# A change to a kernel

A Trainium2 kernel in Tile for eight cores. Each change is traced through the code before it is run; then its result is given, and at the end why.

## The inputs

From the reference program:

~~~python
D_MODEL = 2048
BATCH = 1
SEQ = 256
DEPTH = 2
N_MIXERS = 2
EPS = 1e-6
CHUNK = 128
GMLP_WIDTH = D_MODEL
GMLP_GROUP = 128
GMLP_GROUPS = GMLP_WIDTH // GMLP_GROUP
HEAD_DIM = 128
HEADS_PER_GROUP = D_MODEL // 256
DILATION_CONFIGS = ((128, 1), (512, 4), (2048, 16))
N_DIL = len(DILATION_CONFIGS)
ATTN_WIDTH = HEADS_PER_GROUP * HEAD_DIM
QKV_WIDTH = 3 * N_DIL * ATTN_WIDTH
ROT_DIM = HEAD_DIM // 4
ROPE_THETA = 500000.0
FFN_DIM = 5632
CONV_WIDTH = 3
kernel_name = "hybrid_gmlp_dilated_attn_convffn"
_drawn_inputs = setup_float32
def setup_float32(seed: int = 0) -> dict:
    key = jax.random.key(0)
    ks = jax.random.split(key, 24)
    n_a = (DEPTH + 1) // 2
    n_b = DEPTH // 2
    f32 = jnp.float32
    def dense(k, shape, fan_in):
        return jax.random.normal(k, shape, f32) * (fan_in ** -0.5)
    def gain(k, shape):
        return 1.0 + 0.02 * jax.random.normal(k, shape, f32)
    return {
        "x": jax.random.normal(ks[0], (BATCH, SEQ, D_MODEL), f32),
        "a_ln": gain(ks[1], (n_a, D_MODEL)),
        "a_w_in": dense(ks[2], (n_a, D_MODEL, 2 * GMLP_WIDTH), D_MODEL),
        "a_sgu_ln_g": gain(ks[3], (n_a, GMLP_WIDTH)),
        "a_sgu_ln_b": 0.02 * jax.random.normal(ks[4], (n_a, GMLP_WIDTH), f32),
        "a_w_s": dense(ks[5], (n_a, GMLP_GROUPS, CHUNK, CHUNK), CHUNK),
        "a_b_s": gain(ks[6], (n_a, GMLP_GROUPS, CHUNK)),
        "a_w_out": dense(ks[7], (n_a, GMLP_WIDTH, D_MODEL), GMLP_WIDTH),
        "b_ln": gain(ks[8], (n_b, D_MODEL)),
        "b_w_qkv": dense(ks[9], (n_b, D_MODEL, QKV_WIDTH), D_MODEL),
        "b_w_o": dense(ks[10], (n_b, ATTN_WIDTH, D_MODEL), ATTN_WIDTH),
        "ffn_ln": gain(ks[11], (DEPTH, D_MODEL)),
        "ffn_w_gate": dense(ks[12], (DEPTH, D_MODEL, FFN_DIM), D_MODEL),
        "ffn_w_up": dense(ks[13], (DEPTH, D_MODEL, FFN_DIM), D_MODEL),
        "ffn_conv_w": dense(ks[14], (DEPTH, CONV_WIDTH, FFN_DIM), CONV_WIDTH),
        "ffn_conv_b": 0.02 * jax.random.normal(ks[15], (DEPTH, FFN_DIM), f32),
        "ffn_w_down": dense(ks[16], (DEPTH, FFN_DIM, D_MODEL), FFN_DIM),
        "final_ln": gain(ks[17], (D_MODEL,)),
    }
def setup_float32(seed=0):
    import zlib
    import numpy as np
    out = dict(_drawn_inputs(seed))
    spreads = {}
    factors = {'a_ln': 3.035,
     'a_sgu_ln_g': 7.091,
     'a_sgu_ln_b': 6.998,
     'a_b_s': 4.583,
     'b_ln': 8.0,
     'ffn_ln': 3.277,
     'ffn_conv_b': 4.669,
     'final_ln': 2.82}
    for name, (base, spread) in spreads.items():
        noise = np.random.default_rng([zlib.crc32(name.encode()), seed]).standard_normal(out[name].shape)
        drawn = base * np.exp(spread * noise) if base else spread * noise
        out[name] = __import__('jax').numpy.asarray(drawn.astype(out[name].dtype))
    for name, factor in factors.items():
        out[name] = (out[name] * factor).astype(out[name].dtype)
    return out
def setup_inputs():
    return {k: jnp.asarray(v).astype(jnp.bfloat16) for k, v in setup_float32(0).items()}
~~~

## The kernel

This version passes the check below. Parts that the changes do not touch are left out, as marked.

~~~python
import heapq
import numpy as np
import ml_dtypes
import concourse.bass as bass
from concourse import mybir
BF = mybir.dt.bfloat16
FH = mybir.dt.float16
F32 = mybir.dt.float32
ALU = mybir.AluOpType
ACT = mybir.ActivationFunctionType
AX = mybir.AxisListType
G8 = [list(range(8))]
ALL = ("core_a", "core_b", "hbm")
NEG = -1.0e30
def input_shard_spec():
    return {
        "a_sgu_ln_g": (None, ALL),
        "a_sgu_ln_b": (None, ALL),
        "a_w_s": (None, ALL, None, None),
        "a_b_s": (None, ALL, None),
        "a_w_out": (None, None, ALL),
        "b_ln": (None, ALL),
# ... lines 23 to 55 left out
    def __init__(self):
        self.clk = 0.0
        self.q = []
        self.n = 0
        self.busy = False
    def push(self, t, gen):
        self.n += 1
        heapq.heappush(self.q, (t, self.n, gen))
    def step(self, t, gen):
        self.busy = True
        d = next(gen, None)
        self.busy = False
        if d is not None:
            self.push(t + d, gen)
    def run_due(self):
        while self.q and self.q[0][0] <= self.clk:
            t, _, gen = heapq.heappop(self.q)
            self.step(t, gen)
    def adv(self, dt):
        self.clk += dt
        if not self.busy:
            self.run_due()
    def until(self, t):
        while self.q and self.q[0][0] <= t:
            self.clk = max(self.clk, self.q[0][0])
            t0, _, gen = heapq.heappop(self.q)
            self.step(t0, gen)
        self.clk = max(self.clk, t)
    def need(self, cond):
        while not cond():
            t, _, gen = heapq.heappop(self.q)
            self.clk = max(self.clk, t)
            self.step(t, gen)
    def drain(self):
        while self.q:
            t, _, gen = heapq.heappop(self.q)
            self.clk = max(self.clk, t)
            self.step(t, gen)
def kernel(tc, ins, outs):
# ... lines 95 to 103 left out
    with ExitStack() as es:
        P = es.enter_context(tc.sbuf_pool(name="main", bufs=1))
        T2 = es.enter_context(tc.sbuf_pool(name="t2", bufs=2))
        PS = es.enter_context(tc.psum_pool(name="ps", bufs=6))
        PQ = es.enter_context(tc.psum_pool(name="pq", bufs=2))
        ET = mybir.EngineType
        es.enter_context(tc.manual_schedule(engines={ET.PE, ET.DVE, ET.Activation, ET.SP}))
        S = Sched()
        QD = 3.6
        LAT = [4.2]
        def mm(o, l, r, start, stop, cols, skip=True):
            nc.tensor.matmul(o, l, r, start=start, stop=stop, skip_group_check=skip)
            S.adv(cols * 0.000513)
        def spawn(gen):
            S.push(S.clk, gen)
            if not S.busy:
                S.run_due()
        xt = P.tile([128, 3, 2048], BF, name="xt", tag="wq")
        xo = P.tile([128, 2, 256], BF, name="xo", tag="xo")
        cb = P.tile([128, 1184], BF, name="cbt")
        alr = P.tile([16, 128], BF, name="alr")
        prm = P.tile([13, 704], BF, name="prm", tag="prm")
        bsB = P.tile([128, 2, 128], BF, name="bsB")
        ws = P.tile([128, 2, 128], BF, name="ws")
        gf = P.tile([128, 256], BF, name="gf")
        cs = P.tile([32, 512], FH, name="cst")
# ... lines 130 to 132 left out
        cm = P.tile([16, 512], BF, name="cmt")
# ... lines 134 to 136 left out
        idh = P.tile([128, 160], FH, name="idh")
        identh = idh[:, 0:128]
        cf = P.tile([128, 2, 128], F32, name="cft")
        identf = cf[:, 0, :]
        blk8 = cf[:, 1, :]
        flight = []
        def wload(out_ap, in_ap, depth=3):
            d = nc.sync.dma_start(out=out_ap, in_=in_ap)
            if len(flight) >= depth:
                tc.add_manual_dep(d.ins, flight[-depth].ins.name,
                                  mybir.DependencyInfo(mybir.DependencyClass.Sync, mybir.DependencyReason.DATA),
                                  reason="load pacing")
            flight.append(d)
        wA = P.tile([128, 12288], BF, name="wA", tag="wA")
# ... lines 151 to 156 left out
        def act_params():
            nc.scalar.dma_start(out=ws[:], in_=ins["a_w_s"][0].rearrange("g t s -> t g s"))
            nc.scalar.dma_start(out=bsB[:], in_=ins["a_b_s"][0, :, :].partition_broadcast(128))
            nc.scalar.dma_start(out=prm[0:6, :], in_=ins["ffn_conv_w"][:, :, :].rearrange("l w c -> (l w) c"))
            nc.scalar.dma_start(out=prm[6:8, :], in_=ins["ffn_conv_b"][:, :])
# ... lines 162 to 170 left out
        def load_gu(l, views, order, depth=3):
            for j, c in order:
                    wv, k0 = views[c]
                    nm = ("ffn_w_gate", "ffn_w_up")[j]
                    wload(wv[:, k0:k0 + 2, j, :],
                          ins[nm][l, c * 256:(c + 1) * 256, :].rearrange("(k p) n -> p k n", p=128), depth=depth)
        def load_d(l, wv):
            for c in (0, 1, 2, 5, 3, 4):
                if c == 5:
                    for r0, c0 in ((64, 0), (0, 1024)):
                        wload(wv[r0:r0 + 64, 5, 0:1024], ins["ffn_w_down"][l, 640:704, c0:c0 + 1024],
                              depth=4)
                else:
                    for j in range(2):
                        wload(wv[:, c, j * 1024:(j + 1) * 1024],
                              ins["ffn_w_down"][l, c * 128:(c + 1) * 128, j * 1024:(j + 1) * 1024],
                              depth=3 if l else 6 if c > 2 else 4)
        wG = P.tile([128, 16 * 1408], BF, name="wG", tag="wG")
# ... lines 189 to 191 left out
        wDt = P.tile([128, 6 * 2048], BF, name="wDt", tag="wD")
# ... lines 193 to 195 left out
        wq = P.tile([128, 16, 9, 128], BF, name="wq", tag="wq")
# ... lines 197 to 201 left out
        wo = P.tile([128, 8, 256], BF, name="wo")
# ... lines 203 to 205 left out
        wA2 = P.tile([128, 12288], BF, name="wA2", tag="wA")
        gu1a = wA2[:, 0:8 * 1408].rearrange("p (k two n) -> p k two n", two=2, n=704)
        wD2 = P.tile([128, 6 * 2048], BF, name="wD2", tag="wD")
# ... lines 209 to 213 left out
        wG2 = P.tile([128, 16 * 1408], BF, name="wG2", tag="wG")
        wd1 = wG2[:, 0:6 * 2048].rearrange("p (k n) -> p k n", n=2048)
        load_d(1, wd1)
        warm = P.tile([128, 1], F32, name="warm")
        nc.vector.memset(warm[:], 0.0)
        nc.scalar.activation(warm[:], warm[:], ACT.Gelu_apprx_tanh)
        onesf = P.tile([128, 128], F32, name="onesf")
        nc.vector.memset(onesf[:], 1.0)
        onesb128 = P.tile([128, 128], BF, name="onesb128")
        nc.vector.memset(onesb128[:], 1.0)
        neghalf = P.tile([128, 1], F32, name="neghalf")
        nc.vector.memset(neghalf[:], -0.5)
        meanb = P.tile([128, 1], BF, name="meanb")
# ... lines 227 to 229 left out
        nc.gpsimd.tensor_copy(blk8, cb[:, 928:1056])
        def rank_gather(stream, recv, send, repeat="R p f -> S p R f"):
            with tc.collective(replica_groups=G8, shared_outs=[recv], sems=1, stream=stream) as cc:
                inc = cc.remote_dma_broadcast_einops(recv, send, remote_sem=cc.sems[0], repeat=repeat)
                cc.wait_inc(cc.sems[0], inc, acquire=[recv])
        def rank_a2a(stream, recv, send, pat):
            with tc.collective(replica_groups=G8, shared_outs=[recv], sems=1, stream=stream) as cc:
                inc = cc.remote_dma_broadcast_einops(recv, send, remote_sem=cc.sems[0], rearrange=pat)
                cc.wait_inc(cc.sems[0], inc, acquire=[recv])
        def rsq(out_ap, in_ap):
            nc.gpsimd.tensor_tensor(out_ap, in_ap, neghalf[:], ALU.pow)
        def p2(name):
            return T2.tile([128, 8, 128], FH, name=name, tag="p2", bufs=6)
        hT = [P.tile([128, 2, 128], F32, name=f"hT{h}") for h in range(2)]
        act = [P.tile([128, 6, 128], FH, name=f"act{h}") for h in range(2)]
        class Cur:
            def __init__(self):
                self.g = [None, None]
                self.gT = [0.0, 0.0]
                self.sq = [None, None]
                self.rs = self.rB = None
        cur = [Cur(), Cur()]
        prT = P.tile([128, 6, 16], F32, name="prT")
        wsT = P.tile([128, 2, 128], BF, name="wsT")
        E = P.tile([128, 2, 128], F32, name="E")
        def pc(row, c=0):
            return prT[:, c, row:row + 1]
        KORD = [(2 * (k % 8) + k // 8) for k in range(16)]
        def kt(C, i):
            t = i // 8
            if i % 8 == 0:
                S.need(lambda: C.g[t] is not None)
                if not S.busy:
                    S.until(C.gT[t])
            return C.g[t][:, i % 8, :]
        def bcr(C, n):
            S.need(lambda: C.rB is not None)
            return C.rB[:].unsqueeze(1).to_broadcast([128, n, 128])
        def ag_piece(C, h, t, src):
            g = p2("gat")
            rank_gather(f"d{h}{t}", g[:], src)
            C.g[t] = g
            C.gT[t] = S.clk + LAT[0]
        def stats_tail(C, rs, slack=0.0):
            rsq(rs[:], rs[:])
            yield 0.9
            dg = T2.tile([128, 128], F32, name="dg", tag="f512", bufs=2)
            nc.vector.tensor_scalar(dg[:], identf, rs[:], None, ALU.mult)
            C.rs = rs
            yield 0.7 + slack
            pb = PQ.tile([128, 128], F32, name="pb", tag="pq")
            mm(pb[:], onesf[:], dg[:], True, True, 400)
            rB = T2.tile([128, 128], F32, name="rB", tag="rB", bufs=3)
            nc.scalar.copy(rB[:], pb[:])
            C.rB = rB
        def send_first(C, h, gcol):
            sn = T2.tile([128, 128], FH, name="snd", tag="snd", bufs=8)
            nc.scalar.activation(sn[:], hT[h][:, 0, :], ACT.Copy, scale=gcol)
            ag_piece(C, h, 0, sn[:])
            sq = T2.tile([128, 128], BF, name="sq", tag="snd", bufs=8)
            nc.scalar.activation(sq[:], hT[h][:, 0, :], ACT.Square)
            C.sq[0] = sq
        def send_second(C, h, gcol, slack=0.0):
            sq = T2.tile([128, 128], BF, name="sq", tag="snd", bufs=8)
            nc.scalar.activation(sq[:], hT[h][:, 1, :], ACT.Square)
            sn = T2.tile([128, 65], F32, name="snx", tag="snx", bufs=2)
            nc.scalar.activation(sn[:, 0:64].bitcast(FH), hT[h][:, 1, :], ACT.Copy, scale=gcol)
            yield 1.0 + slack * 0.6
            pss = PQ.tile([128, 1], F32, name="pss", tag="pq")
# ... lines 299 to 301 left out
            g = T2.tile([128, 8, 65], F32, name="gax", tag="gax", bufs=3)
# ... lines 303 to 307 left out
            rs = T2.tile([128, 1], F32, name="rs", tag="rs", bufs=4)
            nc.vector.tensor_reduce(rs[:], g[:, :, 64:65].rearrange("p r o -> p (r o)"), AX.X, ALU.add)
            yield from stats_tail(C, rs, slack)
        alT = P.tile([128, 16], F32, name="alT")
        pal = PQ.tile([128, 16], BF, name="pal", tag="pq")
# ... lines 313 to 315 left out
        def x_stats(C, h):
            sv = T2.tile([128, 1], F32, name="sv", tag="sv", bufs=4)
            nc.scalar.activation(xt[:, 2, :], xt[:, h, :], ACT.Square, scale=2048.0 ** -0.5, accum_out=sv[:])
            yield 2.0
            nc.vector.tensor_scalar(sv[:], sv[:], 1e-6, None, ALU.add)
            yield from stats_tail(C, sv)
        def x_stage(h):
            C = cur[h]
            for t in range(2):
                pt = PS.tile([128, 8, 128], BF, name="ptx", tag="ps")
                for r in range(8):
                    k = 2 * r + t
                    nc.tensor.transpose(pt[:, r, :], xt[:, h, k * 128:(k + 1) * 128], ident)
                    S.adv(0.1)
                g = p2("xT")
                nc.vector.tensor_tensor(g[:], pt[:], alTv[:, t, :].unsqueeze(2).to_broadcast([128, 8, 128]), ALU.mult)
                C.g[t] = g
                C.gT[t] = S.clk + 1.2
# ... lines 334 to 336 left out
        def v_chain(C, h, pv):
            v = T2.tile([128, 256], F32, name="vg", tag="f1k", bufs=4)
            nc.scalar.activation(v[:], pv[:], ACT.Gelu_apprx_tanh, scale=C.rs[:])
            st = T2.tile([128, 6], F32, name="vst", tag="vst")
            nc.vector.bn_stats(st[:], v[:])
            vst = T2.tile([128, 8, 6], F32, name="vsr", tag="vsr")
            rank_gather(f"q{h}", vst[:], st[:])
            yield 1.0 + QD
            mv = T2.tile([128, 2], F32, name="mv", tag="mv")
            nc.vector.bn_aggr(mv[:], vst[:].rearrange("p r s -> p (r s)"))
            rv = T2.tile([128, 1], F32, name="rv", tag="rv")
            nc.vector.tensor_scalar(rv[:], mv[:, 1:2], 1e-6, None, ALU.add)
            rsq(rv[:], rv[:])
            yield 0.9
            vh = T2.tile([128, 256], FH, name="vh", tag="b512", bufs=5)
            nc.vector.tensor_scalar(vh[:], v[:], mv[:, 0:1], rv[:], ALU.subtract, ALU.mult)
            while uT[h] is None or not prepped or (h and not sent0):
                yield 0.2
            yield 0.6
            for g in range(2):
                pm = PQ.tile([128, 128], F32, name="pm", tag="pq")
                mm(pm[:], vh[:, g * 128:(g + 1) * 128], wsT[:, g, :], True, True, 128)
                mx = T2.tile([128, 128], F32, name="mx", tag="f512", bufs=2)
                us = T2.tile([128, 128], FH, name="uvs", tag="snd", bufs=8)
                nc.vector.scalar_tensor_tensor(mx[:], pm[:], pc(8, g), E[:, g, :], ALU.mult, ALU.add)
                nc.vector.tensor_tensor(us[:], mx[:], uT[h][:, g, :], ALU.mult)
                ag_piece(uvg[h], h, g, us[:])
        def v_stage(h):
            C = cur[h]
            pv = PS.tile([128, 256], F32, name="pv", tag="ps")
            for i, k in enumerate(KORD):
                mm(pv[:], kt(C, i), win[:, k, 256:512], i == 0, i == 15, 256)
            S.need(lambda: C.rs is not None)
            spawn(v_chain(C, h, pv))
        def u_stage(h):
            C = cur[h]
            pu = PS.tile([128, 2, 128], F32, name="pu", tag="ps")
            for i, k in enumerate(KORD):
                for t in range(2):
                    mm(pu[:, t, :], win[:, k, t * 128:(t + 1) * 128], kt(C, i), i == 0 and t == 0, i == 15, 128)
            us = T2.tile([128, 2, 128], F32, name="us", tag="f1k", bufs=4)
            nc.vector.tensor_tensor(us[:], pu[:], bcr(C, 2), ALU.mult)
            u = T2.tile([128, 2, 128], F32, name="uT", tag="f1k", bufs=4)
            nc.scalar.activation(u[:], us[:], ACT.Gelu_apprx_tanh)
            uT[h] = u
        def out_piece(h, t, po, grow, C):
            nc.vector.tensor_tensor(hT[h][:, t, :], po[:], hT[h][:, t, :], ALU.add)
            if t == 0:
                send_first(C, h, pc(grow, 0))
        def out_stage(h):
            C = Cur()
            for t in range(2):
                po = PS.tile([128, 128], F32, name="po", tag="ps")
                for i in range(16):
                    mm(po[:], wout[:, KORD[i], t * 128:(t + 1) * 128], kt(uvg[h], i), i == 0, i == 15, 128)
                out_piece(h, t, po, 11, C)
            cur[h] = C
            spawn(send_second(C, h, pc(11, 1), 2.0 * h))
        prepped = []
        def prep():
            pp = PQ.tile([128, 6, 16], BF, name="pp", tag="pq")
            for c in range(6):
                n = 128 if c < 5 else 64
                nc.tensor.transpose(pp[0:n, c, 0:13], prm[:, c * 128:c * 128 + n], ident[0:13, 0:13])
            nc.vector.tensor_copy(prT[:, 0:5, 0:13], pp[:, 0:5, 0:13])
            nc.vector.tensor_copy(prT[0:64, 5, 0:13], pp[0:64, 5, 0:13])
            pw = PQ.tile([128, 2, 128], BF, name="pw", tag="pq")
            for g in range(2):
                nc.tensor.transpose(pw[:, g, :], ws[:, g, :], ident)
            for g in range(2):
                nc.vector.tensor_tensor(wsT[:, g, :], pw[:, g, :], cb[:, 1056:1184], ALU.mult)
            pr = PQ.tile([128, 2, 128], F32, name="pr", tag="pq")
            for g in range(2):
                nc.tensor.matmul(pr[:, g, :], onesb128[:], wsT[:, g, :], start=True, stop=True)
            for g in range(2):
                nc.vector.scalar_tensor_tensor(E[:, g, :], pr[:, g, :], pc(9, g), bsB[:, g, :], ALU.mult, ALU.add)
            prepped.append(1)
        spawn(x_stats(cur[0], 0))
        act_params()
        x_stage(0)
        nc.gpsimd.tensor_copy(xo[:, 0, :], xt[:, 0, bass.ds(pidp * 256, 256)])
        v_stage(0)
        prep()
        u_stage(0)
        spawn(x_stats(cur[1], 1))
        x_stage(1)
        nc.gpsimd.tensor_copy(xo[:, 1, :], xt[:, 1, bass.ds(pidp * 256, 256)])
        v_stage(1)
        for h in range(2):
            for t in range(2):
                pt = PQ.tile([128, 128], BF, name="pt", tag="pq")
                nc.tensor.transpose(pt[:], xo[:, h, t * 128:(t + 1) * 128], ident)
                nc.scalar.copy(hT[h][:, t, :], pt[:])
        u_stage(1)
        out_stage(0)
        def masks():
            yield 2.0
            pm = PQ.tile([128, 384], F32, name="pmk", tag="pq")
            mm(pm[:], cm[:, 0:128], cm[:, 128:512], True, True, 384)
            tri = cb[:, 1056:1184]
            nc.vector.tensor_tensor(cb[:, 0:128], ident, tri, ALU.subtract)
            nc.vector.tensor_scalar(cb[:, 0:128], cb[:, 0:128], -NEG, None, ALU.mult)
            nc.vector.tensor_scalar(cb[:, 384:512], tri, 1.0, -NEG, ALU.subtract, ALU.mult)
            nc.scalar.copy(cb[:, 512:768], pm[:, 128:384])
            for g in (1, 2):
                nc.vector.tensor_tensor(cb[:, g * 128:(g + 1) * 128], pm[:, g * 128:(g + 1) * 128], cb[:, 0:128], ALU.add)
        def new_gate(l):
            gt = P.tile([128, 6, 258], F32, name=f"gate{l}", tag="gate")
            nc.gpsimd.memset(gt[:, :, 0:2], 0.0)
            return gt
        def conv(C, h, l, gt, sl, cs_, pb):
            off = 2 + h * 128
            cv = T2.tile([128, len(cs_), 128], F32, name="cv", tag=f"cv{len(cs_)}", bufs=1)
            cz = cs_[0]
            while C.rB is None or (cs_[0] and not C.evac):
                yield 0.1
            nc.vector.tensor_tensor(gt[:, cs_[0]:cs_[-1] + 1, off:off + 128], pb[:], bcr(C, len(cs_)), ALU.mult)
            C.evac = 1
            for c in cs_:
                n = 128 if c < 5 else 64
                nc.scalar.activation(cv[0:n, c - cz, :], gt[0:n, c, off:off + 128], ACT.Identity,
                                     scale=pc(l * 3 + 2, c)[0:n], bias=pc(6 + l, c)[0:n])
            yield 1.0
            for c in cs_:
                n = 128 if c < 5 else 64
                for w in (1, 0):
                    nc.vector.scalar_tensor_tensor(cv[0:n, c - cz, :], gt[0:n, c, off + w - 2:off + w + 126],
                                                   pc(l * 3 + w, c)[0:n], cv[0:n, c - cz, :], ALU.mult, ALU.add)
                yield 0.5
            c0, c1 = cs_[0], min(cs_[-1] + 1, 5)
            nc.scalar.activation(sl[:, c0:c1, :], cv[:, 0:c1 - c0, :], ACT.Silu)
            if cs_[-1] == 5:
                nc.scalar.activation(sl[64:128, 5, :], cv[0:64, 1, :], ACT.Silu)
            yield 0.8
            if cs_[-1] == 5:
                nc.vector.tensor_tensor(act[h][64:128, 5, :], sl[64:128, 5, :], gt[64:128, 5, off:off + 128], ALU.mult)
                nc.scalar.copy(act[h][0:64, 5, :], act[h][64:128, 5, :])
            nc.vector.tensor_tensor(sl[:, c0:c1, :], sl[:, c0:c1, :], bcr(C, c1 - c0), ALU.mult)
            C.convs.add(cs_[0])
        def up_evac(C, h, pC, sl, c0, n):
            while not C.convs >= ({0} if c0 == 0 else {0, 4}):
                yield 0.1
            nc.vector.tensor_tensor(act[h][:, c0:c0 + n, :], pC[:, 0:n, :], sl[:, c0:c0 + n, :], ALU.mult)
            C.acts += 1
        def wk(wviews, k, j, lo, hi):
            wv, k0 = wviews[k // 2]
            return wv[:, k0 + k % 2, j, lo:hi]
        def gates(h, l, gt, wviews, mid=None):
            C = cur[h]
            C.convs = set()
            C.acts = C.evac = 0
            C.sl = T2.tile([128, 6, 128], FH, name="sl", tag="sl", bufs=2)
            pA = PS.tile([128, 4, 128], F32, name="pA", tag="ps")
            pB = C.pB = PS.tile([128, 2, 128], F32, name="pB", tag="ps")
            for ps, cs_ in ((pA, (0, 1, 2, 3)), (pB, (4,))):
                n = 0
                for i0 in (0, 8):
                    for ci, c in enumerate(cs_):
                        for i in range(i0, i0 + 8):
                            mm(ps[:, ci, :], wk(wviews, KORD[i], 0, c * 128, (c + 1) * 128), kt(C, i), n == 0, i == 15, 128)
                            n += 1
                if ps is pA and mid:
                    mid()
                if ps is pA:
                    spawn(conv(C, h, l, gt, C.sl, (0, 1, 2, 3), pA))
        def ups(h, l, gt, wviews, streamed=False):
            C = cur[h]
            pB = C.pB
            def tail():
                for i in range(16):
                    for jj in range(2):
                        mm(pB[jj * 64:(jj + 1) * 64, 1, :], wk(wviews, KORD[i], jj, 640, 704), kt(C, i), False, i == 15, 64)
                spawn(conv(C, h, l, gt, C.sl, (4, 5), pB))
            order = sorted(range(16), key=lambda i: KORD[i])
            def up(pC, c0, n, i):
                for ci in range(n):
                    mm(pC[:, ci, :], wk(wviews, KORD[i], 1, (c0 + ci) * 128, (c0 + ci + 1) * 128), kt(C, i),
                       KORD[i] == 0 and ci == 0, KORD[i] == 15, 128)
            pC = [PS.tile([128, 3, 128], F32, name="pC", tag="ps") for _ in range(2)]
            for i in order:
# ... lines 517 to 520 left out
            tail()
            if not streamed:
                for i in order:
                    up(pC[1], 3, 2, i)
            spawn(up_evac(C, h, pC[1], C.sl, 3, 2))
        def reduce8(rcv):
            a = T2.tile([128, 4, 128], FH, name="ra", tag="ra")
            nc.vector.tensor_tensor(a[:], rcv[:, 0:4, :], rcv[:, 4:8, :], ALU.add)
            b = T2.tile([128, 2, 128], FH, name="rb", tag="b512", bufs=5)
            nc.vector.tensor_tensor(b[:], a[:, 0:2, :], a[:, 2:4, :], ALU.add)
            c = T2.tile([128, 128], FH, name="rc", tag="snd", bufs=8)
            nc.vector.tensor_tensor(c[:], b[:, 0, :], b[:, 1, :], ALU.add)
            return c
        def red_chain(C, h, t, rcv, grow):
            yield 3.3 if h and t else LAT[0] + 0.3
            c = reduce8(rcv)
            nc.vector.tensor_tensor(hT[h][:, t, :], hT[h][:, t, :], c[:], ALU.add)
            yield 1.1
            if t == 0:
                send_first(C, h, pc(grow, 0))
            else:
                yield from send_second(C, h, pc(grow, 1), 0.2)
        def down_T(h, wd, grow):
            A = cur[h]
            C = Cur()
            cur[h] = C
            for t in range(2):
                snd = T2.tile([128, 8, 128], FH, name="dsn", tag="dsn", bufs=2)
                pbs = [PS.tile([128, 4, 128], F32, name="pdn", tag="ps") for _ in range(2)]
                def dmm(b, ks):
                    for k in ks:
                        for m in range(4):
                            c0 = ((b * 4 + m) * 2 + t) * 128
                            mm(pbs[b][:, m, :], wd[:, k, c0:c0 + 128], act[h][:, k, :], k == 0 and m == 0, k == 4, 128)
                S.need(lambda: A.acts >= 1)
                for b in range(2):
                    dmm(b, (0, 1, 2))
                S.need(lambda: A.acts == 2)
                for m in range(4):
                    for b in range(2):
                        r0 = 64 - 64 * b
                        c0 = (m * 2 + t) * 128
                        mm(pbs[b][:, m, :], wd[r0:r0 + 64, 5, c0:c0 + 128], act[h][r0:r0 + 64, 5, :], False, False, 64)
                for b in range(2):
                    pb = pbs[b]
                    dmm(b, (3, 4))
                    (nc.scalar.copy if b % 2 == 0 else nc.vector.tensor_copy)(snd[:, b * 4:(b + 1) * 4, :], pb[:])
                rcv = p2("rcv")
                rank_a2a(f"d{h}{t}", rcv[:], snd[:], "R p S f -> S p R f")
                spawn(red_chain(C, h, t, rcv, grow))
        gate0 = new_gate(0)
        gates(0, 0, gate0, gu0v, lambda: out_stage(1))
        ups(0, 0, gate0, gu0v, streamed=True)
        spawn(masks())
        gates(1, 0, gate0, gu0v)
# ... lines 576 to 578 left out
        KT = P.tile([128, 3, 256], FH, name="KT", tag="prm")
        V = P.tile([128, 2, 384], FH, name="V", tag="xo")
        QT = [T2.tile([128, 3, 128], FH, name="QT", tag="QT") for _ in range(2)]
# ... lines 582 to 584 left out
        def qk(h, j, i0):
            C = cur[h]
            if i0 == 0:
                qps[h][j] = PS.tile([128, 3, 128], F32, name="pqk", tag="ps")
            pb = qps[h][j]
            for c in range(3):
                for i in range(i0, i0 + 8):
                    mm(pb[:, c, :], wq[:, KORD[i], (3, 0)[j] + c, :], kt(C, i), c == 0 and i == 0, i == 15, 128)
            if i0:
                if j == 0:
                    spawn(rope(h, C, pb, KT[:, :, h * 128:(h + 1) * 128]))
                else:
                    spawn(rope(h, C, pb, QT[h][:], then=attn(h)))
        def v_evac(h, C, pv):
            while C.rs is None:
                yield 0.1
            nc.scalar.activation(V[:, h, :], pv[:], ACT.Copy, scale=C.rs[:])
            vdone[h] = 1
        def v_part(h):
            C = cur[h]
            pv = PS.tile([128, 384], F32, name="pvv", tag="ps")
            for c in range(3):
                for i in range(16):
                    mm(pv[:, c * 128:(c + 1) * 128], kt(C, i), wq[:, KORD[i], 6 + c, :], c == 0 and i == 0, i == 15, 128)
            spawn(v_evac(h, C, pv))
        def rope(h, C, pb, dst, then=None):
            while C.rB is None:
                yield 0.1
            qs = T2.tile([128, 3, 128], FH, name="qs", tag="qs")
            nc.vector.tensor_tensor(qs[:], pb[:], bcr(C, 3), ALU.mult)
            cosb = cs[:, h * 128:(h + 1) * 128].unsqueeze(1).to_broadcast([32, 3, 128])
            sinb = cs[:, 256 + h * 128:256 + (h + 1) * 128].unsqueeze(1).to_broadcast([32, 3, 128])
            nc.vector.tensor_copy(dst, qs[:])
            yield 0.8
            pr_ = PQ.tile([32, 3, 128], F32, name="prt", tag="pq")
            mm(pr_[:], idh[:, 128:160], qs[:], True, True, 384)
            t2 = T2.tile([32, 3, 128], FH, name="t2_", tag="t1", bufs=2)
            nc.vector.tensor_tensor(t2[:], qs[0:32], cosb, ALU.mult)
            t1 = T2.tile([32, 3, 128], FH, name="t1", tag="t1", bufs=2)
            nc.vector.tensor_tensor(t1[:], pr_[:], sinb, ALU.mult)
            nc.vector.tensor_tensor(dst[0:32], t1[:], t2[:], ALU.add)
            if then:
                yield 1.2
                yield from then
            else:
                kdone[h] = 1
        SC = 128.0 ** -0.5
        def attn(h):
            nb = h + 1
            while not kdone[h]:
                yield 0.2
            mb = T2.tile([128, 2], F32, name="mb", tag="mb")
            ps_l = []
            for j in range(nb):
                pb = PS.tile([128, 3, 128], F32, name="psc", tag="ps")
                mo = 0 if j == h else 384
                mm(pb[:], ident, cb[:, mo:mo + 384], True, False, 384)
                for g in range(3):
                    mm(pb[:, g, :], QT[h][:, g, :], KT[:, g, j * 128:(j + 1) * 128], False, g == 2, 128)
                nc.vector.tensor_reduce(mb[:, j:j + 1], pb[:].rearrange("p g k -> p (g k)"), AX.X, ALU.max)
                ps_l.append(pb)
            nm = T2.tile([128, 1], F32, name="nm", tag="nm")
            if nb == 2:
                nc.vector.tensor_tensor(nm[:], mb[:, 0:1], mb[:, 1:2], ALU.max)
                nc.vector.tensor_scalar(nm[:], nm[:], -SC, None, ALU.mult)
            else:
                nc.vector.tensor_scalar(nm[:], mb[:, 0:1], -SC, None, ALU.mult)
            den = T2.tile([128, 2], F32, name="den", tag="den")
            pe = T2.tile([128, 6, 128], FH, name="pe", tag="b1536", bufs=2)
            for j in range(nb):
                nc.scalar.activation(pe[:, j * 3:(j + 1) * 3, :], ps_l[j][:], ACT.Exp, bias=nm[:], scale=SC,
                                     accum_out=den[:, j:j + 1])
            yield 2.0
            if nb == 2:
                nc.vector.tensor_tensor(den[:, 0:1], den[:, 0:1], den[:, 1:2], ALU.add)
            nc.vector.reciprocal(den[:, 0:1], den[:, 0:1])
            nc.vector.tensor_scalar(pe[:, 0:3 * nb, :], pe[:, 0:3 * nb, :], den[:, 0:1], None, ALU.mult)
            while not vdone[h]:
                yield 0.2
            yield 1.2 if nb == 2 else 0.8
            ptp = PS.tile([128, 6, 128], FH, name="ptp", tag="ps")
            for j in range(3 * nb):
                nc.tensor.transpose(ptp[:, j, :], pe[:, j, :], identh)
                S.adv(0.1)
            pT = T2.tile([128, 6, 128], FH, name="pT", tag="b1536", bufs=2)
            nc.vector.tensor_copy(pT[:, 0:3 * nb, :], ptp[:, 0:3 * nb, :])
            yield 1.0 if nb == 2 else 0.7
            po = PQ.tile([128, 128], F32, name="po_", tag="pq")
            n = 0
            for j in range(nb):
                for g in range(3):
                    mm(po[:], V[:, j, g * 128:(g + 1) * 128], pT[:, j * 3 + g, :], n == 0, n == 3 * nb - 1, 128)
                    n += 1
            ob = T2.tile([128, 128], FH, name="ob", tag="snd", bufs=8)
            nc.scalar.copy(ob[:], po[:])
            og = p2("og")
            rank_gather(f"d{h}0", og[:], ob[:])
            yield 3.2
            C = Cur()
            cur[h] = C
            pos = [PS.tile([128, 128], F32, name="po", tag="ps") for t in range(2)]
            for t in range(2):
                for i in range(8):
                    mm(pos[t][:], wo[:, i, t * 128:(t + 1) * 128], og[:, i, :], i == 0, i == 7, 128)
                out_piece(h, t, pos[t], 12, C)
            hb = T2.tile([128, 2, 128], FH, name="hb", tag="b512", bufs=5)
            nc.gpsimd.tensor_copy(hb[:], hT[h][:])
            yield from send_second(C, h, pc(12, 1), 0.5 if h == 0 else 2.5)
            pt = PQ.tile([128, 256], FH, name="pt", tag="pq")
            for t in range(2):
                nc.tensor.transpose(pt[:, t * 128:(t + 1) * 128], hb[:, t, :], identh)
            rsn = T2.tile([128, 256], FH, name="rsn", tag="b512", bufs=5)
            nc.scalar.copy(rsn[:], pt[:])
            rf = T2.tile([128, 256], FH, name="resf", tag="resf")
            rank_a2a(f"q{h}", rf[:], rsn[:], "R (S a) f -> S (a R) f")
            resf[h] = rf
        resf = [None, None]
        olds = [cur[0], cur[1]]
        for h, j, i0 in ((0, 0, 0), (0, 1, 0), (0, 0, 8), (0, 1, 8), (1, 0, 0), (1, 1, 0)):
            qk(h, j, i0)
        v_part(0)
        qk(1, 0, 8)
        qk(1, 1, 8)
        v_part(1)
        S.need(lambda: cur[0] is not olds[0])
        def final_bufs():
            wF = P.tile([128, 16 * 9 * 128], FH, name="wF", tag="wq")
            dsnf = [[wF[:, (h * 2 + j) * 1024:(h * 2 + j + 1) * 1024].rearrange("p (c f) -> p c f", c=8)
                     for j in range(2)] for h in range(2)]
            rcvf = [[wF[:, 4096 + (h * 2 + j) * 1024:4096 + (h * 2 + j + 1) * 1024].rearrange("p (c f) -> p c f", c=8)
                     for j in range(2)] for h in range(2)]
            fint = [wF[:, 8192 + h * 2048:8192 + (h + 1) * 2048].bitcast(BF).rearrange("p (r f) -> p r f", r=8)
                    for h in range(2)]
            return dsnf, rcvf, fint
        dsnf, rcvf, fint = final_bufs()
        def fin_red(h, j, red, ssq):
            yield LAT[0] if h else 3.0
            while resf[h] is None:
                yield 0.3
            last = h == 1 and j == 1
            if last:
                r1 = PQ.tile([128, 128], F32, name="pred", tag="pq")
                mm(r1[:], identh, resf[h][:, 128:256], True, False, 128)
                for r in range(8):
                    mm(r1[:], identh, rcvf[h][j][:, r, :], False, r == 7, 128)
                r1 = r1[:]
            else:
                c = reduce8(rcvf[h][j])
                r1 = red[:, j, :]
                nc.vector.tensor_tensor(r1, c[:], resf[h][:, j * 128:(j + 1) * 128], ALU.add)
                yield 1.3
            junk = T2.tile([128, 128], BF, name="junk", tag="snd", bufs=8)
            nc.scalar.activation(junk[:], r1, ACT.Square, accum_out=ssq[:, j:j + 1])
            if j == 0:
                return
            yield 1.0
            pq_ = PQ.tile([128, 1], F32, name="pfs", tag="pq")
            mm(pq_[:], blk8, ssq[:, 0:1], True, False, 4)
            mm(pq_[:], blk8, ssq[:, 1:2], False, True, 4)
            mf = T2.tile([128, 1], F32, name="mf", tag="mf")
            nc.vector.tensor_scalar(mf[:], pq_[:], 1e-6, None, ALU.add)
            rf = T2.tile([128, 1], F32, name="rf", tag="rf")
            rsq(rf[:], mf[:])
            yield 0.9
            fo = T2.tile([128, 256], BF, name="fo", tag="b512", bufs=5)
            nc.vector.scalar_tensor_tensor(fo[:, 0:128], red[:, 0, :], rf[:], gf[:, 0:128], ALU.mult, ALU.mult)
            nc.vector.scalar_tensor_tensor(fo[:, 128:256], r1, rf[:], gf[:, 128:256], ALU.mult, ALU.mult)
            if h == 0:
                rank_gather(f"q{h}", fint[h], fo[:])
                o = out[0, 0:128, :].rearrange("(r a) (c f) -> (a c) r f", r=8, c=8)
                nc.sync.dma_start(out=o, in_=fint[h])
                return
            for p0, eng in ((0, nc.sync), (64, nc.scalar)):
                rank_gather(f"d{p0 // 64}0", fint[h][p0:p0 + 64], fo[p0:p0 + 64, :])
            for p0, eng in ((0, nc.sync), (64, nc.scalar)):
                o = out[0, 128:256, :].rearrange("(r a) (c f) -> a c r f", r=8, c=8)[p0 // 8:p0 // 8 + 8]
                eng.dma_start(out=o.rearrange("a c r f -> (a c) r f"), in_=fint[h][p0:p0 + 64])
        def down_final(h, wd):
            red = T2.tile([128, 2, 128], F32, name="red", tag="f1k", bufs=4)
            ssq = T2.tile([128, 2], F32, name="ssq", tag="ssq")
            wv = wd.rearrange("p k (c j f) -> p k j c f", c=8, j=2)
            pbj = [[PS.tile([128, 4, 128], F32, name="pdf", tag="ps") for _ in range(2)] for _ in range(2)]
            A = cur[h]
            def dmm(j, b, ks):
                for k in ks:
                    mm(pbj[j][b][:], act[h][:, k, :], wv[:, k, j, b * 4:(b + 1) * 4, :], k == 0 and j == 0, k == 4, 512)
            S.need(lambda: A.acts >= 1)
            for b in range(2):
                dmm(0, b, (0, 1, 2))
            S.need(lambda: A.acts == 2)
            for j in range(2):
                for b in range(2):
                    r0 = 64 - 64 * b
                    mm(pbj[j][b][:], act[h][r0:r0 + 64, 5, :], wv[r0:r0 + 64, 5, j, 0:4, :], j == 1, False, 256)
            for j in range(2):
                snd = dsnf[h][j]
                for b in range(2):
                    pb = pbj[j][b]
                    dmm(j, b, (0, 1, 2, 3, 4) if j else (3, 4))
                    (nc.vector.tensor_copy if b % 2 == 0 else nc.scalar.copy)(snd[:, b * 4:(b + 1) * 4, :], pb[:])
                rank_a2a(f"d{h}{j}", rcvf[h][j], snd, "R (S a) c f -> S (a c) R f")
                spawn(fin_red(h, j, red, ssq))
        LAT[0] = 3.4
        gate1 = new_gate(1)
        gates(0, 1, gate1, gu1v)
        ups(0, 1, gate1, gu1v)
        S.need(lambda: cur[1] is not olds[1])
        gates(1, 1, gate1, gu1v)
        down_final(0, wd1)
        ups(1, 1, gate1, gu1v)
        down_final(1, wd1)
        S.drain()
~~~

## The check

Each version is built for the chip and then run in the instruction-level simulator with its race detector on. The run must end, and the outputs must be finite and agree with the reference within bounds. A version can fail by a data race, a semaphore race, a deadlock, NaN or inf, wrong values, a read of memory that it has not written, or a refusal by the build. The simulator fills memory that was never written with NaN and refuses most reads of bytes that still belong to an earlier tile. Tile gives a tile its slot at its first write; tiles of one tag take their slots in the order in which the code first writes them, while other ready work may be reordered; a deadlock over slots is found when the kernel is built.

## Change 1, to the kernel above

~~~diff
--- before.py
+++ after.py
@@ -707,82 +707,127 @@
         qk(1, 1, 8)
         v_part(1)
         S.need(lambda: cur[0] is not olds[0])
+        PCS = [((0, 128), (128, 128)), ((0, 128), (128, 64), (192, 64))]
         def final_bufs():
             wF = P.tile([128, 16 * 9 * 128], FH, name="wF", tag="wq")
-            dsnf = [[wF[:, (h * 2 + j) * 1024:(h * 2 + j + 1) * 1024].rearrange("p (c f) -> p c f", c=8)
-                     for j in range(2)] for h in range(2)]
-            rcvf = [[wF[:, 4096 + (h * 2 + j) * 1024:4096 + (h * 2 + j + 1) * 1024].rearrange("p (c f) -> p c f", c=8)
-                     for j in range(2)] for h in range(2)]
+            snd = [[wF[:, h * 2048 + f0 * 8:h * 2048 + (f0 + fw) * 8].rearrange("p (c f) -> p c f", c=8)
+                    for f0, fw in PCS[h]] for h in range(2)]
+            rcv = [[wF[:, 4096 + h * 2048 + f0 * 8:4096 + h * 2048 + (f0 + fw) * 8].rearrange("p (c f) -> p c f", c=8)
+                    for f0, fw in PCS[h]] for h in range(2)]
             fint = [wF[:, 8192 + h * 2048:8192 + (h + 1) * 2048].bitcast(BF).rearrange("p (r f) -> p r f", r=8)
                     for h in range(2)]
-            return dsnf, rcvf, fint
+            return snd, rcv, fint
         dsnf, rcvf, fint = final_bufs()
+        def reduce8w(rcv, w):
+            a = T2.tile([128, 4, 128], FH, name="ra", tag="ra")
+            nc.vector.tensor_tensor(a[:, :, 0:w], rcv[:, 0:4, :], rcv[:, 4:8, :], ALU.add)
+            b = T2.tile([128, 2, 128], FH, name="rb", tag="b512", bufs=5)
+            nc.vector.tensor_tensor(b[:, :, 0:w], a[:, 0:2, 0:w], a[:, 2:4, 0:w], ALU.add)
+            c = T2.tile([128, 128], FH, name="rc", tag="snd", bufs=8)
+            nc.vector.tensor_tensor(c[:, 0:w], b[:, 0, 0:w], b[:, 1, 0:w], ALU.add)
+            return c
         def fin_red(h, j, red, ssq):
-            yield LAT[0] if h else 3.0
+            f0, fw = PCS[h][j]
+            last = j == len(PCS[h]) - 1
+            yield 3.0 if h == 0 or last else LAT[0]
             while resf[h] is None:
                 yield 0.3
-            last = h == 1 and j == 1
-            if last:
-                r1 = PQ.tile([128, 128], F32, name="pred", tag="pq")
-                mm(r1[:], identh, resf[h][:, 128:256], True, False, 128)
+            if h and last:
+                r1 = PQ.tile([128, fw], F32, name="pred", tag="pq")
+                mm(r1[:], identh, resf[h][:, f0:f0 + fw], True, False, fw)
                 for r in range(8):
-                    mm(r1[:], identh, rcvf[h][j][:, r, :], False, r == 7, 128)
+                    mm(r1[:], identh, rcvf[h][j][:, r, :], False, r == 7, fw)
                 r1 = r1[:]
             else:
-                c = reduce8(rcvf[h][j])
-                r1 = red[:, j, :]
-                nc.vector.tensor_tensor(r1, c[:], resf[h][:, j * 128:(j + 1) * 128], ALU.add)
-                yield 1.3
+                c = reduce8w(rcvf[h][j], fw)
+                r1 = red[:, f0:f0 + fw]
+                nc.vector.tensor_tensor(r1, c[:, 0:fw], resf[h][:, f0:f0 + fw], ALU.add)
+                yield 1.3 if h == 0 else 0.9
             junk = T2.tile([128, 128], BF, name="junk", tag="snd", bufs=8)
-            nc.scalar.activation(junk[:], r1, ACT.Square, accum_out=ssq[:, j:j + 1])
+            nc.scalar.activation(junk[:, 0:fw], r1, ACT.Square, accum_out=ssq[:, j:j + 1])
             if j == 0:
+                nc.vector.tensor_scalar(ssq[:, 0:1], ssq[:, 0:1], 1e-6 * 256, None, ALU.add)
+            if not (h and last):
+                nc.gpsimd.tensor_tensor(r1, r1, gf[:, f0:f0 + fw], ALU.mult)
+            if not last:
                 return
             yield 1.0
             pq_ = PQ.tile([128, 1], F32, name="pfs", tag="pq")
-            mm(pq_[:], blk8, ssq[:, 0:1], True, False, 4)
-            mm(pq_[:], blk8, ssq[:, 1:2], False, True, 4)
+            for i in range(j + 1):
+                mm(pq_[:], blk8, ssq[:, i:i + 1], i == 0, i == j, 4)
             mf = T2.tile([128, 1], F32, name="mf", tag="mf")
-            nc.vector.tensor_scalar(mf[:], pq_[:], 1e-6, None, ALU.add)
+            nc.vector.tensor_copy(mf[:], pq_[:])
             rf = T2.tile([128, 1], F32, name="rf", tag="rf")
             rsq(rf[:], mf[:])
             yield 0.9
             fo = T2.tile([128, 256], BF, name="fo", tag="b512", bufs=5)
-            nc.vector.scalar_tensor_tensor(fo[:, 0:128], red[:, 0, :], rf[:], gf[:, 0:128], ALU.mult, ALU.mult)
-            nc.vector.scalar_tensor_tensor(fo[:, 128:256], r1, rf[:], gf[:, 128:256], ALU.mult, ALU.mult)
             if h == 0:
+                nc.scalar.activation(fo[:], red[:], ACT.Copy, scale=rf[:])
                 rank_gather(f"q{h}", fint[h], fo[:])
                 o = out[0, 0:128, :].rearrange("(r a) (c f) -> (a c) r f", r=8, c=8)
                 nc.sync.dma_start(out=o, in_=fint[h])
                 return
-            for p0, eng in ((0, nc.sync), (64, nc.scalar)):
-                rank_gather(f"d{p0 // 64}0", fint[h][p0:p0 + 64], fo[p0:p0 + 64, :])
-            for p0, eng in ((0, nc.sync), (64, nc.scalar)):
-                o = out[0, 128:256, :].rearrange("(r a) (c f) -> a c r f", r=8, c=8)[p0 // 8:p0 // 8 + 8]
-                eng.dma_start(out=o.rearrange("a c r f -> (a c) r f"), in_=fint[h][p0:p0 + 64])
+            nc.scalar.activation(fo[:, 0:f0], red[:, 0:f0], ACT.Copy, scale=rf[:])
+            nc.vector.scalar_tensor_tensor(fo[:, f0:256], r1, rf[:], gf[:, f0:256], ALU.mult, ALU.mult)
+            NP = 4
+            w = 128 // NP
+            for i in range(NP):
+                rank_gather(("d00", "d01", "d10", "d11")[i], fint[h][i * w:(i + 1) * w], fo[i * w:(i + 1) * w, :])
+            for i in range(NP):
+                o = out[0, 128:256, :].rearrange("(r a) (c f) -> a c r f", r=8, c=8)[i * w // 8:(i + 1) * w // 8]
+                (nc.scalar if i % 2 else nc.sync).dma_start(
+                    out=o.rearrange("a c r f -> (a c) r f"), in_=fint[h][i * w:(i + 1) * w])
         def down_final(h, wd):
-            red = T2.tile([128, 2, 128], F32, name="red", tag="f1k", bufs=4)
-            ssq = T2.tile([128, 2], F32, name="ssq", tag="ssq")
-            wv = wd.rearrange("p k (c j f) -> p k j c f", c=8, j=2)
-            pbj = [[PS.tile([128, 4, 128], F32, name="pdf", tag="ps") for _ in range(2)] for _ in range(2)]
+            red = T2.tile([128, 256], F32, name="red", tag="f1k", bufs=4)
+            ssq = T2.tile([128, 3], F32, name="ssq", tag="ssq")
+            wv = wd.rearrange("p k (c f) -> p k c f", c=8)
             A = cur[h]
-            def dmm(j, b, ks):
+            banks = [(j, f0, fw, c0, 512 // fw) for j, (f0, fw) in enumerate(PCS[h]) for c0 in range(0, 8, 512 // fw)]
+            pbs = [PS.tile([128, 512], F32, name="pdf", tag="ps") for _ in banks]
+            started = [False] * 4
+            def view(i, ca, cn):
+                fw = banks[i][2]
+                return pbs[i][:, ca * fw:(ca + cn) * fw].rearrange("p (c f) -> p c f", f=fw)
+            def dmm(i, ks):
+                j, f0, fw, c0, cn = banks[i]
                 for k in ks:
-                    mm(pbj[j][b][:], act[h][:, k, :], wv[:, k, j, b * 4:(b + 1) * 4, :], k == 0 and j == 0, k == 4, 512)
+                    mm(view(i, 0, cn), act[h][:, k, :], wv[:, k, c0:c0 + cn, f0:f0 + fw], not started[i], k == 4, 512)
+                    started[i] = True
+            def tails(i, half):
+                j, f0, fw, c0, cn = banks[i]
+                r0 = 64 - 64 * half
+                ca = max(c0, 4 * half)
+                n = min(cn, 4)
+                mm(view(i, ca - c0, n), act[h][r0:r0 + 64, 5, :],
+                   wv[r0:r0 + 64, 5, ca - 4 * half:ca - 4 * half + n, f0:f0 + fw], not started[i], False, n * fw // 2)
+                started[i] = True
             S.need(lambda: A.acts >= 1)
-            for b in range(2):
-                dmm(0, b, (0, 1, 2))
+            for i in range(2):
+                dmm(i, (0, 1, 2))
             S.need(lambda: A.acts == 2)
-            for j in range(2):
-                for b in range(2):
-                    r0 = 64 - 64 * b
-                    mm(pbj[j][b][:], act[h][r0:r0 + 64, 5, :], wv[r0:r0 + 64, 5, j, 0:4, :], j == 1, False, 256)
-            for j in range(2):
+            tails(0, 0)
+            tails(1, 1)
+            if h:
+                tails(2, 0)
+                tails(3, 1)
+                tails(3, 0)
+                tails(2, 1)
+            else:
+                tails(2, 0)
+                tails(3, 1)
+            for j in range(len(PCS[h])):
+                fw = PCS[h][j][1]
                 snd = dsnf[h][j]
-                for b in range(2):
-                    pb = pbj[j][b]
-                    dmm(j, b, (0, 1, 2, 3, 4) if j else (3, 4))
-                    (nc.vector.tensor_copy if b % 2 == 0 else nc.scalar.copy)(snd[:, b * 4:(b + 1) * 4, :], pb[:])
-                rank_a2a(f"d{h}{j}", rcvf[h][j], snd, "R (S a) c f -> S (a c) R f")
+                bi = [i for i in range(4) if banks[i][0] == j]
+                for i in bi:
+                    dmm(i, (0, 1, 2, 3, 4) if j else (3, 4))
+                    if len(bi) == 2:
+                        c0 = banks[i][3]
+                        (nc.scalar.copy if i % 2 else nc.vector.tensor_copy)(snd[:, c0:c0 + 4, :], view(i, 0, 4))
+                if len(bi) == 1:
+                    nc.vector.tensor_copy(snd[:, 0:4, :], view(bi[0], 0, 4))
+                    nc.scalar.copy(snd[:, 4:8, :], view(bi[0], 4, 4))
+                rank_a2a(("d00", "d01", "d10", "d11", "d00")[h * 2 + j], rcvf[h][j], snd, "R (S a) c f -> S (a c) R f")
                 spawn(fin_red(h, j, red, ssq))
         LAT[0] = 3.4
         gate1 = new_gate(1)
~~~

### Trace

1. The hunks in order.
 - `PCS`: column pieces per half; h=0 has 128+128, h=1 has 128+64+64.
 - `final_bufs`: re-slices `wF` (tag `wq`) into send, receive and `fint` views.
 - `reduce8w`: `reduce8` with width `w`; tags `ra`, `b512`, `snd`.
 - `fin_red`: new delays, `ssq` with three columns, eps folded into `ssq[:, 0:1]`, gain applied early on gpsimd, `fo` partly by ScalarE, four final gathers of 32 partitions.
 - `down_final`: four `[128, 512]` F32 tiles of tag `ps`, `view`, `started`, `tails`, new evacuation and stream names.

2. `wF` ranges, in FH elements. Sends for h=0 are 0–1024 and 1024–2048. For h=1 they are 2048–3072, 3072–3584 and 3584–4096. Receives are the same plus 4096, ending at 8192. `fint` starts at 8192 and ends at 12288, below 18432. Nothing overlaps. The pattern `"R (S a) c f -> S (a c) R f"` takes [128, 8, 64] to [128, 8, 64], with S=8 and a=16. The shapes close.

3. Does `banks` cover every output column?
 - For h=0, 512//128 = 4, so the banks are (j0,c0=0), (j0,c0=4), (j1,0), (j1,4).
 - For h=1, piece 0 gives banks 0 and 1. Pieces 1 and 2 have 512//64 = 8, so bank 2 is (j1, c 0..7) and bank 3 is (j2, c 0..7).
 That makes four each time, matching `[False] * 4`. Each tile is 2048 bytes, one PSUM bank. A moving operand such as `wv[:, k, 0:8, 128:192]` has 512 elements. This closes.

4. Do the 64-row tails read loaded weights? `load_d` puts columns 0–1023 in rows 64–127 and columns 1024–2047 in rows 0–63, both at `[..., 5, 0:1024]`, which is c index 0..3. `tails(i, 0)` uses r0=64 with ca..ca+4 from 0. `tails(i, 1)` uses r0=0, ca=4, index `ca - 4 * half` = 0..4. For h=1 `tails(3, 1)` writes `view(3, 4, 4)`, columns 256–511, from c 4..7. This is correct.

5. Are the accumulation flags sound? Banks 0 and 1 start at k=0 and continue. In h=1 bank 2, `tails(2, 0)` starts and clears the bank's bits over 128 partitions, writing columns 0–255. `tails(2, 1)` runs without start on 256–511, where the bits are clear, so it overwrites. Bank 3 does the same in the opposite order. Then `dmm` with k=0..4 adds everywhere. By the written-bits rule in the Trainium skill's PSUM page the values are right if the writes land in order.

6. Do those writes land apart? The h=1 sequence is `tails(2, 0)` on rows 64–127 to bank 2, `tails(3, 1)` on rows 0–63 to bank 3, `tails(3, 0)` on rows 64–127 to bank 3, `tails(2, 1)` on rows 0–63 to bank 2. Each K=64 instruction occupies half of the array's rows. `tails(3, 1)` and `tails(3, 0)` are adjacent, use disjoint row groups and write the same bank over the same four quadrants. The Trainium skill's PSUM page says that different row tiles cannot access one PSUM bank at the same time and that software must synchronise them; its measurements give a collision even for disjoint columns.

7. Does anything in the code separate that pair? Both are `mm` calls in succession with no full-row matmul between them, and both target the one tile `pbs[3]`, so Tile gives queue order only. The Trainium skill's TensorE page describes matmuls in distinct row groups as overlapping by nearly their whole duration while still completing in order. `tails(3, 0)` does need rows 64–127, which `tails(2, 0)` holds, so it starts about when `tails(2, 0)` finishes; `tails(3, 1)` started just after that one and ends just after it. The overlap may be only a few nanoseconds, but no line excludes it.

8. Did the old tails have this? There `r0 = 64 - 64 * b` with `pbj[j][b]` gave every bank exactly one row half, and `down_T` likewise. The h=0 branch of the new code keeps that: banks 0 and 2 take rows 64–127, banks 1 and 3 take rows 0–63. Only the h=1 banks 2 and 3 mix halves. This stays open as a possible bank conflict.

9. Evacuation. For h=1, j=1 VectorE copies `view(2, 0, 4)` and ScalarE copies `view(2, 4, 4)` from one bank. These are two engines on one tile, and Tile serialises same-bank pairs of engines. This closes.

10. Emission order of `ssq` in h=1. Piece 1 spawns at t1 and emits its Square at t1+3.4+0.9 = t1+4.3. Piece 2 spawns after `dmm(3, ...)`, 5×512×0.000513 = 1.31 later. It emits its reduction at t1+4.31 and the `blk8` matmuls at t1+5.31. All three columns are written first. `resf[1]` could delay piece 1, but `A.acts == 2` needs `rB`, and `attn` sets `resf[h]` right after `send_second` with no further yield. This closes.

11. Eps and gain. 256e-6 is added once per partition; eight partitions at 1/2048 give 1e-6, if `blk8` carries 1/2048 (its constant lies in the left-out `_consts`). The gpsimd product on `r1` follows the Square that reads the ungained value, and Tile orders that write after the read. `r1` there is SBUF `red`, legal for gpsimd; the PSUM case is excluded by `not (h and last)`. `fo[:, 0:192]` takes gained `red`, and `fo[:, 192:256]` multiplies by `gf` itself.

12. Slots and streams. Tag `ps` still takes four tiles, first written in order 0,1,2,3. `pq` holds `pred` and `pfs`, two slots, as before. Widths in `snd`, `ra`, `b512` do not grow. Stream `d00` carries the h=1 third exchange and then a gather, each with its own collective. The 32-partition gathers start at 0, 32, 64, 96, and the output slices are `[i*4:(i+1)*4]` of a=16, which fits.

13. Weighing: arithmetic, shapes, flags and slots close. The one open fault is the mixed row halves of h=1 banks 2 and 3, above all the adjacent row-tile pair into `pbs[3]`, closed by no printed line and warned against by the PSUM rules; whether the detector reports so narrow an overlap is uncertain. The forecast is a PSUM bank conflict in the h=1 tails, with a pass nearly as likely.

Verdict before the run: it fails with a data race (chance of passing: 47 in 100).

### Result

The version failed with a data race.

~~~text
concourse.bass_interp.WorkerRaceCondition: Worker process crashed during simulation: 1 (exit code 1), 2 (exit code 1), 5 (exit code 1), 6 (exit code 1), 7 (exit code 1), 8 (exit code 1)
Worker 1 raised bass_rust.PsumBankConflict: PSUM bank conflict (core 0): PE WRITE(pdf_2568) and the earlier PE WRITE(pdf_2568) both use PSUM bank 3, partitions 0-31, and nothing orders them: the earlier instruction is PE instruction #3162 and engine PE is only synchronized with PE instructions through #3112. PSUM collision: two Tensor Engine matmuls from different row tiles (stationary operands at SBUF partitions 0 and 64, tiling mode 64x128) write the same PSUM bank quadrant (partitions 0-127 and 0-127) without ordering. The PE array runs different row tiles of one tiling mode concurrently; o [cut]
Prior Instruction I-2582 :  PE Matmult out=[dt.float32@pdf_2568_set+256:[[512, 128], [1, 256]]] in=[dt.bfloat16@wG2_237_set+10432:[[22528, 64], [256, 4], [1, 64]], dt.float16@act1_267_set+640:[[768, 64], [1, 128]]] start_tensor_calc=True stop_tensor_calc=False tile_size=(64, 128) tile_position=(0, 0) ldweights=False  layer=timed_kernel
Current Instruction I-2583 :  PE Matmult out=[dt.float32@pdf_2568_set:[[512, 128], [1, 256]]] in=[dt.bfloat16@wG2_237_set+1452224:[[22528, 64], [256, 4], [1, 64]], dt.float16@act1_267_set+49792:[[768, 64], [1, 128]]] start_tensor_calc=False stop_tensor_calc=False tile_size=(64, 128) tile_position=(64, 0) ldweights=False  layer=timed_kernel
Prior Instruction Traceback:
File "kernel.py", line 840, in kernel
down_final(1, wd1)
File "kernel.py", line 812, in down_final
tails(3, 1)
File "kernel.py", line 801, in tails
mm(view(i, ca - c0, n), act[h][r0:r0 + 64, 5, :],
File "kernel.py", line 115, 
~~~

## Trying a fix

Steps 6 and 7 found it. The message's prior PE Matmult is `tails(3, 1)`, at `tile_position=(0, 0)`; the current one, at `(64, 0)`, is `tails(3, 0)`; both write `pdf_2568` in bank 3. `tails(2, 0)` and `tails(2, 1)` mix halves too. Every bank needs one row half.

~~~diff
--- before.py
+++ after.py
@@ -783,7 +783,7 @@
             wv = wd.rearrange("p k (c f) -> p k c f", c=8)
             A = cur[h]
-            banks = [(j, f0, fw, c0, 512 // fw) for j, (f0, fw) in enumerate(PCS[h]) for c0 in range(0, 8, 512 // fw)]
+            banks = [(j, f0, fw, c0, 4) for j, (f0, fw) in enumerate(PCS[h]) for c0 in (0, 4)]
             pbs = [PS.tile([128, 512], F32, name="pdf", tag="ps") for _ in banks]
-            started = [False] * 4
+            started = [False] * len(banks)
             def view(i, ca, cn):
                 fw = banks[i][2]
@@ -792,5 +792,5 @@
                 j, f0, fw, c0, cn = banks[i]
                 for k in ks:
-                    mm(view(i, 0, cn), act[h][:, k, :], wv[:, k, c0:c0 + cn, f0:f0 + fw], not started[i], k == 4, 512)
+                    mm(view(i, 0, cn), act[h][:, k, :], wv[:, k, c0:c0 + cn, f0:f0 + fw], not started[i], k == 4, cn * fw)
                     started[i] = True
             def tails(i, half):
@@ -806,26 +806,12 @@
                 dmm(i, (0, 1, 2))
             S.need(lambda: A.acts == 2)
-            tails(0, 0)
-            tails(1, 1)
-            if h:
-                tails(2, 0)
-                tails(3, 1)
-                tails(3, 0)
-                tails(2, 1)
-            else:
-                tails(2, 0)
-                tails(3, 1)
+            for i in range(len(banks)):
+                tails(i, i % 2)
             for j in range(len(PCS[h])):
-                fw = PCS[h][j][1]
                 snd = dsnf[h][j]
-                bi = [i for i in range(4) if banks[i][0] == j]
-                for i in bi:
+                for i in (2 * j, 2 * j + 1):
                     dmm(i, (0, 1, 2, 3, 4) if j else (3, 4))
-                    if len(bi) == 2:
-                        c0 = banks[i][3]
-                        (nc.scalar.copy if i % 2 else nc.vector.tensor_copy)(snd[:, c0:c0 + 4, :], view(i, 0, 4))
-                if len(bi) == 1:
-                    nc.vector.tensor_copy(snd[:, 0:4, :], view(bi[0], 0, 4))
-                    nc.scalar.copy(snd[:, 4:8, :], view(bi[0], 4, 4))
+                    c0 = banks[i][3]
+                    (nc.scalar.copy if i % 2 else nc.vector.tensor_copy)(snd[:, c0:c0 + 4, :], view(i, 0, 4))
                 rank_a2a(("d00", "d01", "d10", "d11", "d00")[h * 2 + j], rcvf[h][j], snd, "R (S a) c f -> S (a c) R f")
                 spawn(fin_red(h, j, red, ssq))
~~~

Each piece now has two tiles, even ones fed from rows 64 to 127 and odd ones from rows 0 to 63, so no bank mixes row halves. For h=1 that takes six `ps` tiles, exactly `bufs=6`; the older tiles' evacuations are emitted before tile 2 is first written. The 128+64+64 pieces stay. The remaining risk is a hidden fault in the later exchanges or gathers, which the first run never reached; a pass is likely. Chance of passing: 83 in 100.

The patched version passed the check.

The pass confirms that one row half per bank cures the collision. It gives up the four-bank packing: for h=1, pieces 1 and 2 take two 256-column matmuls per `k` where the change took one of 512. "Every bank needs one row half" is too strong, since synchronising the halves would also do. No other printed bank mixes halves. The six-slot count held when the kernel was built; the patched version was not run on a chip.

## Why change 1 failed

The rule comes from the PSUM page that step 6 cites and from the message: matmuls of different row tiles of one tiling mode may not write one bank and quadrant unsynchronised, and queue order within TensorE is not enough.

Before the change each bank's tail had one row half, through `r0 = 64 - 64 * b` with `pbj[j][b]`. `512 // fw` became 8 for the 64-wide pieces, so all eight chunks of a piece went into one bank while their tail weights stayed in two row halves.

A chip would be exposed too: that page gives a measured error 1004 at 4 or more fp32 columns per matmul, and these write 256. This pair was not run on a chip.

The trace in hindsight. The forecast was right, and steps 6 and 7 decided it. One clause of step 6 is false of this pair: "its measurements give a collision even for disjoint columns". The page's disjoint-column measurement is for two different engines; for two row tiles it gives error 1004 at 4 or more columns and silently wrong sums at 1–2. That disjoint columns do not save two row tiles is supplied by the message.

Step 7's "a few nanoseconds" is a guess at timing. The result settles step 13's doubt: the detector asks for ordering, not a measured overlap. Step 8's suspicion of bank 2 is not reported, since the run stopped at bank 3; the patched version separates its halves as well. Step 11 rests on the left-out `blk8` constant, and the pass agrees with its arithmetic.

To carry over. When a change repacks matmul outputs into fewer PSUM banks, list for each bank the start partitions of the operands of every partial-row matmul writing it. Two different row tiles of one tiling mode that write one bank and quadrant need synchronisation or separate banks, even where their columns are disjoint.
